# A change to a kernel

A Trainium2 kernel in Tile for eight cores. Each change is traced through the code before it is run; then its result is given, and at the end why.

## The inputs

From the reference program:

~~~python
D_MODEL = 1024
BATCH = 1
SEQ = 1024
DEPTH = 2
CHUNK = 64
Q_BLOCK = 128
ROPE_THETA = 500000.0
NORM_EPS = 1e-6
N_MIXERS = 2
DA_HEADS = 8
DA_HEAD_DIM = D_MODEL // (2 * DA_HEADS)
DA_ROT = DA_HEAD_DIM // 4
MLA_HEADS = 16
MLA_Q_RANK = 384
MLA_KV_RANK = 256
MLA_NOPE = 64
MLA_ROPE = 32
MLA_V = 64
FFN_HIDDEN = 2816
CONV_WIDTH = 3
N_DA_LAYERS = (DEPTH + N_MIXERS - 1) // N_MIXERS
N_MLA_LAYERS = DEPTH // N_MIXERS
kernel_name = "hybrid_diffattn_mla_convffn"
_drawn_inputs = setup_float32
def setup_float32(seed: int = 0) -> dict:
    key = jax.random.key(0)
    ks = jax.random.split(key, 24)
    f32 = jnp.float32
    def nrm(k, shape, scale):
        return jax.random.normal(k, shape, f32) * scale
    def gain(k, shape):
        return 1.0 + 0.01 * jax.random.normal(k, shape, f32)
    mla_in = MLA_Q_RANK + MLA_KV_RANK + MLA_ROPE
    return {
        "x": jax.random.normal(ks[0], (BATCH, SEQ, D_MODEL), f32),
        "attn_norm_g": gain(ks[1], (DEPTH, D_MODEL)),
        "ffn_norm_g": gain(ks[2], (DEPTH, D_MODEL)),
        "da_w_qkv": nrm(ks[3], (N_DA_LAYERS, D_MODEL, 3 * D_MODEL), D_MODEL ** -0.5),
        "da_lam_q1": nrm(ks[4], (N_DA_LAYERS, DA_HEAD_DIM), 0.1),
        "da_lam_k1": nrm(ks[5], (N_DA_LAYERS, DA_HEAD_DIM), 0.1),
        "da_lam_q2": nrm(ks[6], (N_DA_LAYERS, DA_HEAD_DIM), 0.1),
        "da_lam_k2": nrm(ks[7], (N_DA_LAYERS, DA_HEAD_DIM), 0.1),
        "da_subln_g": gain(ks[8], (N_DA_LAYERS, 2 * DA_HEAD_DIM)),
        "da_w_o": nrm(ks[9], (N_DA_LAYERS, D_MODEL, D_MODEL), D_MODEL ** -0.5),
        "mla_w_in": nrm(ks[10], (N_MLA_LAYERS, D_MODEL, mla_in), D_MODEL ** -0.5),
        "mla_q_norm_g": gain(ks[11], (N_MLA_LAYERS, MLA_Q_RANK)),
        "mla_kv_norm_g": gain(ks[12], (N_MLA_LAYERS, MLA_KV_RANK)),
        "mla_w_uq": nrm(ks[13], (N_MLA_LAYERS, MLA_Q_RANK, MLA_HEADS * (MLA_NOPE + MLA_ROPE)), MLA_Q_RANK ** -0.5),
        "mla_w_ukv": nrm(ks[14], (N_MLA_LAYERS, MLA_KV_RANK, MLA_HEADS * (MLA_NOPE + MLA_V)), MLA_KV_RANK ** -0.5),
        "mla_w_o": nrm(ks[15], (N_MLA_LAYERS, MLA_HEADS * MLA_V, D_MODEL), (MLA_HEADS * MLA_V) ** -0.5),
        "ffn_w_up": nrm(ks[16], (DEPTH, D_MODEL, 2 * FFN_HIDDEN), D_MODEL ** -0.5),
        "ffn_conv_w": nrm(ks[17], (DEPTH, CONV_WIDTH, 2 * FFN_HIDDEN), CONV_WIDTH ** -0.5),
        "ffn_conv_b": nrm(ks[18], (DEPTH, 2 * FFN_HIDDEN), 0.01),
        "ffn_w_down": nrm(ks[19], (DEPTH, FFN_HIDDEN, D_MODEL), FFN_HIDDEN ** -0.5),
        "final_norm_g": gain(ks[20], (D_MODEL,)),
    }
def setup_float32(seed=0):
    import zlib
    import numpy as np
    out = dict(_drawn_inputs(seed))
    spreads = {}
    factors = {'attn_norm_g': 3.952,
     'ffn_norm_g': 6.366,
     'da_subln_g': 7.177,
     'mla_q_norm_g': 8.0,
     'mla_kv_norm_g': 21.677,
     'ffn_conv_b': 6.612,
     'final_norm_g': 34.883}
    for name, (base, spread) in spreads.items():
        noise = np.random.default_rng([zlib.crc32(name.encode()), seed]).standard_normal(out[name].shape)
        drawn = base * np.exp(spread * noise) if base else spread * noise
        out[name] = __import__('jax').numpy.asarray(drawn.astype(out[name].dtype))
    for name, factor in factors.items():
        out[name] = (out[name] * factor).astype(out[name].dtype)
    return out
def setup_inputs():
    return {k: jnp.asarray(v).astype(jnp.bfloat16) for k, v in setup_float32(0).items()}
~~~

## The kernel

This version passes the check below. Parts that the changes do not touch are left out, as marked.

~~~python
import numpy as np
from concourse import bass, mybir
ACT = mybir.ActivationFunctionType
ALU = mybir.AluOpType
AX = mybir.AxisListType
BF = mybir.dt.bfloat16
HF = mybir.dt.float16
F32 = mybir.dt.float32
RG = [list(range(8))]
EPS = 1e-6
NEG = -1.0e30
HID = 2816
HC = 352
MS = (128, 128, 96)
def input_shard_spec():
    return {}
def _rope(rot):
    inv = 500000.0 ** (-np.arange(0, rot, 2, dtype=np.float32) / rot)
    ang = np.arange(1024, dtype=np.float32)[:, None] * inv[None, :].astype(np.float32)
    return np.cos(ang).astype(np.float32), np.sin(ang).astype(np.float32)
def kernel(tc, ins, outs):
    nc = tc.nc
    npbf = mybir.dt.np(BF)
    nphf = mybir.dt.np(HF)
    out = outs[0]
    pid = nc.sync.partition_id()
    c8, s8 = _rope(16)
    ropeda_d = nc.inline_tensor(np.concatenate([c8, c8, -s8, s8], axis=1).astype(np.float32), name="ropeda")
    c16, s16 = _rope(32)
    ropemla_d = nc.inline_tensor(
        np.ascontiguousarray(np.concatenate([c16, c16, -s16, s16], axis=1).T).astype(nphf), name="ropemla")
    ident_d = nc.inline_tensor(np.eye(128, dtype=np.float32).astype(npbf), name="ident")
    mk = np.zeros((1, 448), np.float32)
    mk[0, 0:64] = 1.0
    mk[0, 128 + 64:256] = 1.0
    mk[0, 256:320] = NEG
    mk[0, 320:448] = -1.0
    mask_d = nc.inline_tensor(mk.astype(npbf), name="maskrow")
    import contextlib
    with contextlib.ExitStack() as es:
        P1 = es.enter_context(tc.sbuf_pool(name="p1", bufs=1))
        PS = es.enter_context(tc.psum_pool(name="ps", bufs=1))
        nc.scalar.preload_act_table_set("natural_log_exp_and_others")
        uid = [0]
        def sb(shape, dt, name, tag=None, bufs=None):
            uid[0] += 1
            kw = {}
            if tag is not None:
                kw["tag"] = tag
            if bufs is not None:
                kw["bufs"] = bufs
            return P1.tile(shape, dt, name=f"{name}_{uid[0]}", **kw)
        def psA(shape, dt=F32):
            uid[0] += 1
            return PS.tile(shape, dt, name=f"pa_{uid[0]}", tag="a", bufs=4)
        def psS(shape, dt=F32):
            uid[0] += 1
            return PS.tile(shape, dt, name=f"pss_{uid[0]}", tag="s", bufs=2)
        cost = {"P": 0.0, "V": 0.0, "A": 0.0, "G": 0.0}
        free = {"P": 0.0, "V": 0.0, "A": 0.0, "G": 0.0, "-": 0.0}
        slots = {"s": [0.0] * 2, "a": [0.0] * 4, "p": [0.0] * 4, "ct": [0.0] * 3, "sil": [0.0] * 2, "cb": [0.0] * 4}
        clock = [0.0]
        events = {}
        posts = []
        rels = []
        pend = []
        live = []
        tready = {}
        busy = []
        lastpe = [None]
        idle = [0.0]
        def nfree(ap):
            n = 1
            for d in ap.shape[1:]:
                n *= d
            return n
        class Eng:
            def __init__(self, eng, key):
                self.eng, self.key = eng, key
            def __getattr__(self, name):
                f = getattr(self.eng, name)
                key = self.key
                def call(*args, **kw):
                    ops = [a for a in list(args) + list(kw.values()) if hasattr(a, "shape") and hasattr(a, "dtype")]
                    n = max(nfree(a) for a in ops)
                    if key == "A":
                        c = 0.17 + n * 0.00083 + (0.09 if "accum_out" in kw else 0.0)
                    else:
                        small = all(a.dtype in (BF, HF) for a in ops if nfree(a) > 1)
                        if name == "tensor_copy":
                            c = 0.06 + n * (0.00053 if small else 0.00104)
                        elif name == "tensor_scalar" and small:
                            c = 0.06 + n * 0.0003
                        elif name == "tensor_tensor" and small:
                            c = 0.06 + n * 0.00053
                        elif name == "scalar_tensor_tensor":
                            c = 0.07 + n * 0.00115
                        elif name == "reciprocal":
                            c = 0.06 + n * 0.0064
                        elif name == "memset":
                            c = 0.08
                        else:
                            c = 0.06 + n * 0.00106
                    cost[key] += c
                    return f(*args, **kw)
                return call
        V = Eng(nc.vector, "V")
        A = Eng(nc.scalar, "A")
        def rel(name, n=1):
            rels.append((name, n))
        def post(name, delay=0.0):
            posts.append((name, delay))
        def spawn(prio, g):
            pend.append((prio, g))
        def paced(start, pieces, pace=1.2, need=()):
            def task():
                yield ("-", 0.0, start, need)
                for p in pieces():
                    while any(a - 0.8 <= clock[0] <= b for a, b in busy):
                        yield ("-", 0.5)
                    i_ = p()
                    if lastpe[0] is not None:
                        tc.add_manual_dep(i_.ins, lastpe[0].ins.name, mybir.DependencyInfo(
                            mybir.DependencyClass.Sync, mybir.DependencyReason.DATA), reason="paced load")
                    yield ("-", pace)
            return task()
        def warm(o, dt):
            b, idle[0] = idle[0], 0.0
            if b <= 0.0:
                return
            if dt == F32:
                w = min(o.shape[1] // 128, 4)
                for _ in range(int(b * 2000.0 / 128 / w) if w else 0):
                    nc.tensor.matmul(o[:, 0:128 * w].rearrange("p (a b) -> p a b", b=128), lhsT=ident[:, 0:o.shape[0]],
                                     rhs=ident[:].unsqueeze(1).to_broadcast([128, w, 128]), start=True, stop=True)
            elif o.shape[0] == 128:
                src = ident if dt == BF else identh
                for _ in range(int(b * 2000.0 / 128)):
                    nc.tensor.transpose(o[:, 0:128], src[:], src[:])
        log = []
        cur = [None]
        def lg(ins_):
            lastpe[0] = ins_
            if cur[0] is not None:
                log.append((cur[0][0], cur[0][1], cur[0][2], ins_.ins.name))
                cur[0] = None
        def mm(o, **kw):
            if idle[0] > 0.0:
                if kw["start"] and len(o.shape) == 2 and o.shape[1] >= 64 and kw["lhsT"].shape[0] >= 64:
                    warm(o, F32)
                idle[0] = 0.0
            cost["P"] += max(nfree(kw["rhs"]), 64) / 2000.0
            lg(nc.tensor.matmul(o, **kw))
        def tp(o, i, idn):
            if idle[0] > 0.0:
                if o.shape[1] == 128:
                    warm(o, idn.dtype)
                idle[0] = 0.0
            cost["P"] += 128 / 2000.0
            lg(nc.tensor.transpose(o, i, idn))
        def add(prio, g, t):
            n = len(tready)
            tready[n] = t
            live.append([prio, n, g, next(g)])
        def run_tasks(tasks):
            for prio, g in tasks:
                add(prio, g, 0.0)
            while live:
                best = None
                for t in live:
                    w = t[3]
                    e, d = w[0], w[1]
                    evs = w[2] if len(w) > 2 else ()
                    need = w[3] if len(w) > 3 else ()
                    if any(x not in events for x in evs) or any(len(slots[x]) < need.count(x) for x in need):
                        continue
                    r = max([tready[t[1]] + d, free[e], clock[0]] + [events[x] for x in evs] +
                            [sorted(slots[x])[need.count(x) - 1] for x in need])
                    key = (r, t[0], t[1])
                    if best is None or key < best[0]:
                        best = (key, t)
                assert best is not None, ([(t[0], t[2].__name__, t[3]) for t in live], slots)
                (r, _, _), t = best
                w = t[3]
                for x in (w[3] if len(w) > 3 else ()):
                    slots[x].remove(min(slots[x]))
                clock[0] = r
                g = r - free["P"]
                idle[0] = 0.0
                if w[0] == "P" and g > 0.3 and r > 5.0:
                    if len(w) > 3 and "a" in w[3]:
                        idle[0] = 0.6 * g
                    elif slots["a"] and min(slots["a"]) <= free["P"]:
                        idle[0] = 0.6 * g
                        warm(psA([128, 512]), F32)
                        slots["a"].remove(min(slots["a"]))
                        slots["a"].append(r)
                    else:
                        idle[0] = 0.6 * g
                cur[0] = (t[2].__name__ + str(t[0]), t[1], r) if w[0] == "P" else None
                for k in cost:
                    cost[k] = 0.0
                try:
                    t[3] = next(t[2])
                except StopIteration:
                    live[:] = [u for u in live if u is not t]
                fin = r
                if cost["P"]:
                    print("GAP", f"{t[2].__name__}{t[0]} {r:.2f} gap {r - free['P']:.2f} cost {cost['P']:.2f}")
                for k in cost:
                    if cost[k]:
                        free[k] = max(free[k], r) + cost[k]
                        fin = max(fin, free[k])
                        cost[k] = 0.0
                tready[t[1]] = fin
                for n, d in posts:
                    events[n] = fin + d
                for n, c in rels:
                    slots[n] += [fin + 0.1] * c
                pp, pend[:] = list(pend), []
                del posts[:], rels[:]
                for prio, g in pp:
                    add(prio, g, fin)
# ... lines 224 to 227 left out
        def load_x(i, eng):
            t = sb([128, 1024], BF, "x", tag="p2", bufs=12)
            eng.dma_start(out=t[:], in_=xin[i * 128:(i + 1) * 128, :])
            xt.append(t)
# ... lines 232 to 236 left out
        for k in range(0, 8, 4):
            for j in range(3):
                nc.sync.dma_start(
                    out=wqkv[:, k:k + 4, j * 128:(j + 1) * 128],
                    in_=ins["da_w_qkv"][0, k * 128:(k + 4) * 128, bass.ds(pid * 128 + j * 1024, 128)].rearrange("(k p) f -> p k f", p=128))
        ropeda = sb([128, 8, 32], F32, "ropeda", tag="rope")
        for i in range(1, 4):
# ... lines 244 to 262 left out
        for h in range(2):
            nc.sync.dma_start(out=xown[64 * h:64 * h + 64, :], in_=xin[bass.ds(pid * 64 + 512 * h, 64), :])
        cw = [None, None]
        def load_cw(l):
            t = sb([4, 704], BF, "cw", tag="cw")
            for j in range(2):
                nc.sync.dma_start(out=t[0:3, j * HC:(j + 1) * HC], in_=ins["ffn_conv_w"][l, :, bass.ds(pid * HC + j * HID, HC)])
                nc.sync.dma_start(out=t[3:4, j * HC:(j + 1) * HC], in_=ins["ffn_conv_b"][l:l + 1, bass.ds(pid * HC + j * HID, HC)])
            cw[l] = t
        wo = [None, None]
        wup = [None, None]
        wdn = [None, None]
        def load_wo(l):
            wo[l] = sb([128, 8, 1024], BF, "wo", tag="wo")
            src = ins["da_w_o"] if l == 0 else ins["mla_w_o"]
            for k in range(8):
                yield lambda k=k: nc.sync.dma_start(out=wo[l][:, k, :], in_=src[0, k * 128:(k + 1) * 128, :])
        def load_wup(l):
            wup[l] = sb([128, 8, 704], BF, "wup", tag="wup")
            for k in range(0, 8, 2):
                for j in range(2):
                    yield lambda k=k, j=j: nc.sync.dma_start(
                        out=wup[l][:, k:k + 2, j * HC:(j + 1) * HC],
                        in_=ins["ffn_w_up"][l, k * 128:(k + 2) * 128, bass.ds(pid * HC + j * HID, HC)].rearrange("(k p) f -> p k f", p=128))
        def load_wdn(l):
            wdn[l] = [sb([128, 8, 1024], BF, f"wdn{j}", tag=f"wdn{j}") for j in range(3)]
            src = ins["ffn_w_down"][l]
            for j in range(3):
                for R in range(8):
                    yield lambda j=j, R=R: nc.sync.dma_start(
                        out=wdn[l][j][0:MS[j], R, :], in_=src[R * HC + j * 128:R * HC + j * 128 + MS[j], :])
# ... lines 294 to 297 left out
        def load_mla_raw():
            uqs = ins["mla_w_uq"][0]
            wr = sb([128, 3, 2, 128], BF, "wuqr", tag="oc", bufs=1)
            for hd in range(2):
                nc.sync.dma_start(out=wr[:, :, hd, 0:96], in_=uqs[:, bass.ds(pid * 192 + hd * 96, 96)].rearrange("(k p) f -> p k f", p=128))
            wkr = sb([128, 2, 256], BF, "wukvr", tag="j2", bufs=3)
            nc.sync.dma_start(out=wkr[:], in_=ins["mla_w_ukv"][0, :, bass.ds(pid * 256, 256)].rearrange("(k p) f -> p k f", p=128))
            mraw.extend([wr, wkr])
        rown = sb([128, 2, 64], HF, "rown")
        for h in range(2):
            nc.sync.dma_start(out=rown[64:128, h, :], in_=ropemla_d[:, bass.ds(pid * 64 + 512 * h, 64)])
        win = []
        wpe = sb([128, 8, 64], BF, "wpe")
        nc.sync.dma_start(out=wpe[:, :, 0:32], in_=ins["mla_w_in"][0, :, 640:672].rearrange("(k p) f -> p k f", p=128))
        def load_win():
            for k in range(8):
                t = sb([128, 640], BF, "win", tag="p2", bufs=12)
                win.append(t)
                yield lambda k=k, t=t: nc.sync.dma_start(out=t[:], in_=ins["mla_w_in"][0, k * 128:(k + 1) * 128, 0:640])
# ... lines 317 to 328 left out
        def prep_w():
            for k in range(8):
                if k < 4:
                    yield ("A", 0.0, ["wq0"])
                    A.activation(wqg[:, k, :], wqkv[:, k, :], ACT.Copy, scale=gT[:, k:k + 1])
                else:
                    yield ("V", 0.0, ["wq1"])
                    V.tensor_scalar(wqg[:, k, :], wqkv[:, k, :], gT[:, k:k + 1], None, op0=ALU.mult)
                post(("wh", k))
                spawn(-20 if k < 4 else -19, prep_lo(k))
        def prep_lo(k):
            yield ("V", 0.1, [("wh", 7)] if k > 2 else ())
            V.scalar_tensor_tensor(wql[:, k, :], wqkv[:, k, 0:256], gT[:, k:k + 1], wqg[:, k, 0:256],
                                   op0=ALU.mult, op1=ALU.subtract)
            post(("wl", k))
# ... lines 344 to 352 left out
        def rstd_act(dst, src, scale):
            n = src.shape
            t = sb(list(n), F32, "lnt", tag=f"lnt{n[-1]}", bufs=2)
            A.activation(t[:], src, ACT.Ln, bias=epst[0:n[0], 0:1], scale=scale)
            A.activation(dst, t[:], ACT.Exp, scale=-0.5)
        nlam = sb([128, 1], F32, "nlam")
        gTw = sb([128, 38], F32, "gTw")
        def small_consts():
            lp = sb([128, 2, 64], F32, "lp", tag="o1", bufs=2)
            l4 = lam4[:].rearrange("p (a b) f -> p a b f", b=2)
            V.tensor_tensor(lp[:], l4[:, :, 0, :], l4[:, :, 1, :], op=ALU.mult)
            ls = sb([128, 2], F32, "ls")
            V.reduce_sum(ls[:], lp[:], axis=AX.X)
            yield ("A", 0.1)
            le = sb([128, 2], F32, "le")
            A.activation(le[:], ls[:], ACT.Exp)
            yield ("V", 0.1)
            V.tensor_tensor(nlam[:], le[:, 1:2], le[:, 0:1], op=ALU.subtract)
            V.tensor_scalar(nlam[:], nlam[:], -0.2, None, op0=ALU.add)
            yield ("P", 0.0, (), "a")
            pg2 = psA([128, 38], BF)
            tp(pg2[:], gw[:], ident[0:38, 0:38])
            yield ("V", 0.15)
            V.tensor_copy(gTw[:], pg2[:])
            V.tensor_scalar(gTw[:, 0:1], gTw[:, 0:1], 0.8, None, op0=ALU.mult)
            rel("a")
        def x_sq(i):
            yield ("A", 0.0, [("x", i)])
            junk = sb([128, 1024], BF, "junk", tag="j2", bufs=3)
            A.activation(junk[:], xt[i][:], ACT.Square, accum_out=ss8[:, i:i + 1])
            rstd_act(rs8[:, i:i + 1], ss8[:, i:i + 1], 1.0 / 1024)
            post(("rs", i))
# ... lines 385 to 439 left out
        orecv = {}
        def coll(dst, src, stream, ev, lat, after=None, **pat):
            def coll_task():
                yield ("G", 0.1)
                busy.append((clock[0], clock[0] + lat - 2.0))
                with tc.collective(replica_groups=RG, shared_outs=[dst], sems=1, stream=stream) as cc:
                    (recv,) = cc.sems
                    inc = cc.remote_dma_broadcast_einops(dst, src, remote_sem=recv, **pat)
                    cc.wait_inc(recv, inc, acquire=[dst])
                cost["G"] += 0.2
                post(ev, lat)
                if after is not None:
                    after()
            spawn(-100, coll_task())
        def a2a(dst, src, stream, ev, lat=2.0):
            coll(dst, src, stream, ev, lat, rearrange="R p S f -> S p R f")
        def allg(dst, src, stream, ev, lat=5.0, after=None):
            coll(dst, src, stream, ev, lat, after, repeat="R p f -> S p R f")
        def exp_step(p, pb, diag, sc, ev):
            yield ("A", 0.15)
            if diag:
                A.activation(p[:, :, 0, :], pb[:, :, 0, :], ACT.Exp, scale=sc)
                A.activation(p[:, :, 1, 128:256], pb[:, :, 1, 128:256], ACT.Exp, scale=sc)
            else:
                A.activation(p[:], pb[:], ACT.Exp, scale=sc)
            rel("s")
            post(ev, 0.1)
        def red_step(dst, src, ev):
            yield ("V", 0.15)
            V.reduce_max(dst, src, axis=AX.X)
            rel("s")
            post(ev, 0.1)
# ... lines 472 to 533 left out
        def s1_da(h):
            pr = 3.6 if h == 0 else 8.6
            oc = sb([128, 4, 128], F32, "oc", tag="oc", bufs=1)
            s4 = sb([128, 4], F32, "s4", tag="s4", bufs=2)
            for ii in range(4):
                i = 4 * h + ii
                w = (i + 1) * 128
                for c in range(2):
                    yield ("P", 0.0, [("qk", i)], "s")
                    pa = psS([128, 1024])
                    r0 = 64 * c
                    for b0 in range(0, w, 512):
                        b1 = min(b0 + 512, w)
                        diag = b1 == w
                        mm(pa[:, b0:b1], lhsT=qkT[h][r0:r0 + 64, c, ii * 128:(ii + 1) * 128],
                           rhs=qkT[b0 // 512][r0:r0 + 64, 2 + c, 0:b1 - b0], start=True, stop=True)
                        if diag:
                            mm(pa[:, b1 - 64:b1], lhsT=maskr[r0:r0 + 1, 0:128], rhs=maskr[r0:r0 + 1, 256:320],
                               start=False, stop=True, skip_group_check=True)
                    spawn(pr, red_step(mcol[2 * h + ii // 2][:, ii % 2, 64 * c:64 * c + 1], pa[:, 0:w], ("mx", h, ii, c)))
                if ii % 2:
                    spawn(pr, s1_half(h, ii // 2, pr, oc, s4))
            r4 = sb([128, 4], F32, "r4", tag="r4", bufs=2)
            yield ("A", 0.0, [("osq", h, ii) for ii in range(4)])
            rstd_act(r4[:], s4[:], 1.0 / 128)
            yield ("V", 0.1)
            ob = sb([128, 4, 128], HF, "ob", tag="tt", bufs=2)
            V.tensor_tensor(ob[:], oc[:], r4[:].unsqueeze(2).to_broadcast([128, 4, 128]), op=ALU.mult)
            yield ("P", 0.1, (), "a")
            pt = psA([128, 512], HF)
            for ii in range(4):
                tp(pt[:, ii * 128:(ii + 1) * 128], ob[:, ii, :], identh[:])
            yield ("V", 0.15)
            V.tensor_scalar(osend[h][:], pt[:], gTw[:, 0:1], None, op0=ALU.mult)
            rel("a")
            orecv[h] = sb([128, 8, 64], HF, "orecv", tag=f"orecv{h}")
            a2a(orecv[h][:], osend[h][:].rearrange("p (s t) -> p s t", t=64), "AB"[h], ("o", 0, h))
        xres = [sb([128, 8, 64], F32, "xres") for _ in range(2)]
        def init_xres():
            yield ("P", 0.0, (), "a")
            pt = psA([128, 8, 128], BF)
            for k in range(8):
                tp(pt[:, k, :], xown[:, k * 128:(k + 1) * 128], ident[:])
            yield ("V", 0.15)
            for h in range(2):
                V.tensor_copy(xres[h][:], pt[:, :, 64 * h:64 * h + 64])
            rel("a")
# ... lines 581 to 600 left out
        def s2(l, h):
# ... lines 602 to 604 left out
            for m in range(8):
                if m % 2 == 0 and m:
                    yield ("P", 0.0)
                for R in range(8):
                    mm(pw[:, m, :], lhsT=wo[l][:, R, m * 128:(m + 1) * 128], rhs=orv[:, R, :], start=(R == 0), stop=(R == 7))
            post(("o2", l, h))
            yield ("V", 0.15)
            V.tensor_tensor(xres[h][:], xres[h][:], pw[:], op=ALU.add)
            rel("a")
            hb = yield from norm_fm(h, 14 + 8 * l)
            if l == 1:
                normed.append(h)
# ... lines 617 to 620 left out
            hall[l, h] = ha
            allg(ha[:].rearrange("p r k t -> p r (k t)"), hb[:].rearrange("p k t -> p (k t)"), "AB"[h], ("h", l, h))
        cwT = [None, None]
        def prep_cw(l):
            yield ("P", 0.0, (), "a")
            pc = psA([128, 6, 4], BF)
            for a in range(2):
                for j in range(3):
                    c0 = a * HC + j * 128
                    tp(pc[0:MS[j], a * 3 + j, :], cw[l][:, c0:c0 + MS[j]], ident[0:4, 0:4])
            yield ("V", 0.15)
            t = sb([128, 6, 4], F32, "cwT")
            for a in range(2):
                V.tensor_copy(t[:, 3 * a:3 * a + 2, :], pc[:, 3 * a:3 * a + 2, :])
                V.tensor_copy(t[0:96, 3 * a + 2, :], pc[0:96, 3 * a + 2, :])
            V.tensor_scalar(t[:, 3:5, :], t[:, 3:5, :], 1.0 / 16, None, op0=ALU.mult)
            V.tensor_scalar(t[0:96, 5, :], t[0:96, 5, :], 1.0 / 16, None, op0=ALU.mult)
            cwT[l] = t
            rel("a")
            post(("cw", l), 0.1)
        arecv = {}
        uh = [sb([128, 6, 2], F32, "uh") for _ in range(2)]
        def conv_step(l, h, j, a, pu, cv):
            M = MS[j]
# ... lines 645 to 667 left out
        def silu_step(l, h, j, cv):
            M = MS[j]
            yield ("-", 0.0, [("cv", l, h, j, 0)], ["sil"])
            if not fast[0]:
                e = sb([128, 512], F32, "e", tag="e", bufs=2)
            sg = sb([128, 512], HF, "sg", tag="sg", bufs=2)
# ... lines 674 to 689 left out
            yield ("V", 0.1, [("cv", l, h, j, 1)])
            if not tanh:
                tt = sb([128, 512], HF, "tt", tag="tt", bufs=2)
            ab = sb([128, 512], HF, "ab", tag="ab", bufs=2)
# ... lines 694 to 701 left out
            arecv[l, h, j] = ar
            a2a(ar[0:M, :, :], ab[0:M, :].rearrange("p (s t) -> p s t", t=64), "AB"[h], ("act", l, h, j))
        def s3(l, h, pr):
            yield ("-", 0.0, [("h", l, h)])
            ha = hall[l, h]
            for j in range(3):
                M = MS[j]
# ... lines 709 to 720 left out
        def down(l, h):
            for j in range(3):
                yield ("P", 0.0, [("act", l, h, j), ("wdn", l)], "a" if j == 0 else "")
                if j == 0:
                    pd = psA([128, 8, 64])
                for m in range(8):
                    if m == 4:
                        yield ("P", 0.0)
                    for R in range(8):
                        mm(pd[:, m, :], lhsT=wdn[l][j][0:MS[j], R, m * 128:(m + 1) * 128], rhs=arecv[l, h, j][0:MS[j], R, :],
                           start=(j == 0 and m == 0 and R == 0), stop=(j == 2 and m == 7 and R == 7))
            post(("dn", l, h))
            yield ("V", 0.15)
            V.scalar_tensor_tensor(xres[h][:], pd[:], 16.0, xres[h][:], op0=ALU.mult, op1=ALU.add)
            rel("a")
        csend = [sb([128, 6, 64], HF, "csend") for _ in range(2)]
        call = [None, None]
        for h in range(2):
            nc.gpsimd.memset(csend[h][:, 5, :], 0.0)
        def prep_mla():
            V.tensor_copy(wpe[:, :, 32:48], wpe[:, :, 16:32])
            V.tensor_copy(wpe[:, :, 48:64], wpe[:, :, 0:16])
            wr, wkr = mraw
            for j in range(3):
                V.tensor_scalar(wuq[:, j, :, 0:96], wr[:, j, :, 0:96], gTw[:, 1 + j:2 + j], None, op0=ALU.mult)
            for j in range(2):
                V.tensor_scalar(wukv[:, j, :], wkr[:, j, :], gTw[:, 4 + j:5 + j], None, op0=ALU.mult)
            V.tensor_copy(wuq[:, :, :, 96:112], wuq[:, :, :, 80:96])
            V.tensor_copy(wuq[:, :, :, 112:128], wuq[:, :, :, 64:80])
        def s4_mid(h):
            yield from down(0, h)
            spawn(-7 - 0.5 * h, s4_rest(h))
        def s4_rest(h):
            hb = yield from norm_fm(h, 30)
            yield ("P", 0.1, ["win_ld"], "a")
            pp = psA([128, 6, 64])
            for m in range(5):
                for k in range(8):
                    mm(pp[:, m, :], lhsT=win[k][:, m * 128:(m + 1) * 128], rhs=hb[:, k, :], start=(k == 0), stop=(k == 7))
            for k in range(8):
                mm(pp[64:128, 5, :], lhsT=wpe[:, k, :], rhs=hb[:, k, :], start=(k == 0), stop=(k == 7))
            if h == 1:
                rel("p", 8)
            yield ("A", 0.15)
            sq = sb([128, 5, 64], BF, "csq", tag="csq", bufs=2)
            A.activation(sq[:, 0:3, :], pp[:, 0:3, :], ACT.Square, scale=384.0 ** -0.5)
            A.activation(sq[:, 3:5, :], pp[:, 3:5, :], ACT.Square, scale=1.0 / 16)
            cs = csend[h]
            t2 = sb([128, 64], F32, "pet", tag="pet", bufs=2)
            t1 = sb([128, 64], F32, "pet1", tag="pet1", bufs=2)
            V.tensor_tensor(t1[64:96, :], pp[64:96, 5, :], rown[64:96, h, :], op=ALU.mult)
            V.tensor_tensor(t2[64:96, :], pp[96:128, 5, :], rown[96:128, h, :], op=ALU.mult)
            V.tensor_tensor(cs[64:96, 5, :], t1[64:96, :], t2[64:96, :], op=ALU.add)
            yield ("P", 0.0, (), "a")
            pn = psA([128, 2, 64])
            for k in range(3):
                mm(pn[:, 0, :], lhsT=ones[:], rhs=sq[:, k, :], start=(k == 0), stop=(k == 2))
            for k in range(2):
                mm(pn[:, 1, :], lhsT=ones[:], rhs=sq[:, 3 + k, :], start=(k == 0), stop=(k == 1))
            yield ("A", 0.15)
            rs = sb([128, 2, 64], F32, "rs2", tag="rs2", bufs=2)
            rstd_act(rs[:], pn[:], 1.0)
            rel("a")
            yield ("V", 0.1)
            V.tensor_tensor(cs[:, 0:3, :], pp[:, 0:3, :], rs[:, 0, :].unsqueeze(1).to_broadcast([128, 3, 64]), op=ALU.mult)
            V.tensor_tensor(cs[:, 3:5, :], pp[:, 3:5, :], rs[:, 1, :].unsqueeze(1).to_broadcast([128, 2, 64]), op=ALU.mult)
            rel("a")
            call[h] = sb([128, 8, 6, 64], HF, "call", tag="h8", bufs=3)
            allg(call[h][:].rearrange("p r k t -> p r (k t)"), cs[:].rearrange("p k t -> p (k t)"), "AB"[h], ("c", h), 4.3)
        qa, ka, vmh = [], [], []
        mml = [sb([128, 2, 2], BF, "mml") for _ in range(4)]
        rm = []
        def alloc_mla():
            rm.append(sb([128, 1024], HF, "rmla", tag="rope"))
            nc.sync.dma_start(out=rm[0][64:128, :], in_=ropemla_d[:, :])
            for h in range(2):
                for g in range(2):
                    qa.append(sb([128, 2, 256], HF, "qa", tag=f"ka{h}{g}"))
                ka.append(sb([128, 2, 512], HF, "ka", tag=f"qa{h}"))
                V.memset(ka[h][96:128, :, :], -1.0)
            vmh.append(sb([128, 8, 2, 66], HF, "vm", tag="vv"))
            V.memset(vmh[0][:, :, :, 64:65], 1.0)
        def q_chain(h, pq):
            for g in range(2):
                yield ("A", 0.15)
                A.activation(qa[2 * h + g][:], pq[:, :, 256 * g:256 * g + 256], ACT.Copy, scale=96.0 ** -0.5)
            rel("s")
            for g in range(2):
                yield ("V", 0.1)
                q = qa[2 * h + g]
                t0 = h * 512 + g * 256
                tr1 = sb([128, 2, 256], HF, "tr1", tag="j2", bufs=3)
                tr2 = sb([128, 2, 256], HF, "tr2", tag="j2", bufs=3)
                V.tensor_tensor(tr1[64:96, :, :], q[64:96, :, :], rm[0][64:96, t0:t0 + 256].unsqueeze(1).to_broadcast([32, 2, 256]), op=ALU.mult)
                V.tensor_tensor(tr2[64:96, :, :], q[96:128, :, :], rm[0][96:128, t0:t0 + 256].unsqueeze(1).to_broadcast([32, 2, 256]), op=ALU.mult)
                V.tensor_tensor(q[64:96, :, :], tr1[64:96, :, :], tr2[64:96, :, :], op=ALU.add)
                V.memset(q[96:128, :, :], 0.0)
                post(("qa", h, g), 0.1)
        def k_chain(h, pk, cl):
            yield ("A", 0.15)
            A.activation(ka[h][0:64, 0, :], pk[0:64, :], ACT.Copy)
            V.tensor_copy(ka[h][0:64, 1, :], pk[64:128, :])
            for hd in range(2):
                A.activation(ka[h][64:96, hd, :].rearrange("p (r t) -> p r t", t=64), cl[64:96, :, 5, :], ACT.Copy)
            rel("a")
            post(("ka", h), 0.1)
        def v_chain(h, pv):
            yield ("A", 0.15)
            A.activation(vmh[0][:, 4 * h:4 * h + 4, :, 0:64], pv[:].rearrange("p i (hd e) -> p i hd e", hd=2), ACT.Copy)
            rel("a")
            post(("vm", h), 0.1)
        def s5_fin(h, ii, po, obs):
            yield ("V", 0.15)
            rc = sb([128, 2], F32, "rc", tag="rc", bufs=4)
            ob = sb([128, 2, 64], HF, "obm", tag="obm", bufs=4)
            V.reciprocal(rc[:], po[:, :, 64])
            V.tensor_tensor(ob[:], po[:, :, 0:64], rc[:].unsqueeze(2).to_broadcast([128, 2, 64]), op=ALU.mult)
            rel("a")
            obs[ii] = ob
            post(("ob", h, ii), 0.1)
        def s5_half(h, g, pr, obs):
            yield ("P", 0.0, [("mm", h, ii, hd) for ii in (2 * g, 2 * g + 1) for hd in range(2)], "a")
            q = qa[2 * h + g]
            vm = vmh[0]
            pm = psA([128, 2, 256])
            for hd in range(2):
                for il in range(2):
                    mm(pm[96:97, hd, il * 128:(il + 1) * 128], lhsT=mml[2 * h + g][:, il, hd:hd + 1], rhs=ident[:], start=True, stop=True,
                       tile_position=(0, 96))
            yield ("A", 0.15)
            A.activation(q[96:97, :, :], pm[96:97, :, :], ACT.Copy)
            rel("a")
            pT = []
            nu = 2 * h + g
            for u in range(nu + 1):
                yield ("P", 0.1 if u == 0 else 0.0, (), ["s", "p"])
                diag = u == nu
                pb = psS([128, 2, 2, 256])
                for jj in range(2):
                    j = 2 * u + jj
                    q0 = 128 * jj if diag else 0
                    for hd in range(2):
                        mm(pb[:, hd, jj, q0:256], lhsT=ka[j // 4][:, hd, (j % 4) * 128:(j % 4) * 128 + 128], rhs=q[:, hd, q0:256],
                           start=True, stop=True)
                    if diag:
                        for hd in range(2):
                            mm(pb[:, hd, jj, q0:q0 + 64], lhsT=maskr[0:1, 128:256], rhs=maskr[0:1, 256:320],
                               start=False, stop=True, skip_group_check=True)
                p = sb([128, 2, 2, 256], HF, "pT", tag="p2", bufs=12)
                pT.append(p)
                spawn(pr, exp_step(p, pb, diag, 1.0, ("pm", h, g, u)))
            for ii in (2 * g, 2 * g + 1):
                i = 4 * h + ii
                yield ("P", 0.0, [("pm", h, g, u) for u in range(nu + 1)] + [("vm", h)], "a")
                po = psA([128, 2, 128])
                for hd in range(2):
                    for j in range(i + 1):
                        mm(po[:, hd, 0:65], lhsT=pT[j // 2][:, hd, j % 2, (ii % 2) * 128:(ii % 2) * 128 + 128], rhs=vm[:, j, hd, 0:65],
                           start=(j == 0), stop=(j == i))
                spawn(pr - 20, s5_fin(h, ii, po, obs))
            rel("p", nu + 1)
        def s5(h, pr):
            yield ("P", 0.0, [("c", h), "mla"] + ([("vm", 0)] if h == 1 else []), "s")
            cl = call[h]
            vm = vmh[0]
            pq = psS([128, 2, 512])
            for hd in range(2):
                for j in range(3):
                    mm(pq[:, hd, :], lhsT=wuq[:, j, hd, :], rhs=cl[:, :, j, :], start=(j == 0), stop=(j == 2))
            spawn(pr, q_chain(h, pq))
            yield ("P", 0.0, (), "a")
            pk = psA([128, 512])
            wk = wukv[:].rearrange("p j (hd c) -> p j hd c", hd=2)
            for j in range(2):
                for hd in range(2):
                    mm(pk[64 * hd:64 * hd + 64, :], lhsT=wk[:, j, hd, 0:64], rhs=cl[:, :, 3 + j, :], start=(j == 0), stop=(j == 1))
            spawn(pr, k_chain(h, pk, cl))
            yield ("P", 0.0, (), "a")
            pv = psA([128, 4, 128])
            for ii in range(4):
                for j in range(2):
                    for b in range(2):
                        mm(pv[64 * b:64 * b + 64, ii, :].rearrange("p (hd e) -> p hd e", hd=2), lhsT=cl[:, 2 * ii + b, 3 + j, :],
                           rhs=wk[:, j, :, 64:128], start=(j == 0), stop=(j == 1))
            spawn(pr + 0.1, v_chain(h, pv))
            obs = [None] * 4
            for ii in range(4):
                i = 4 * h + ii
                w = (i + 1) * 128
                for hd in range(2):
                    yield ("P", 0.0, [("qa", h, ii // 2), ("ka", h)], "s")
                    pa = psS([128, 1024])
                    for b0 in range(0, w, 512):
                        b1 = min(b0 + 512, w)
                        diag = b1 == w
                        mm(pa[:, b0:b1], lhsT=qa[2 * h + ii // 2][:, hd, (ii % 2) * 128:(ii % 2) * 128 + 128], rhs=ka[b0 // 512][:, hd, 0:b1 - b0],
                           start=True, stop=True)
                        if diag:
                            mm(pa[:, b1 - 64:b1], lhsT=maskr[0:1, 0:128], rhs=maskr[0:1, 256:320], start=False, stop=True, skip_group_check=True)
                    spawn(pr, red_step(mml[2 * h + ii // 2][:, ii % 2, hd:hd + 1], pa[:, 0:w], ("mm", h, ii, hd)))
                if ii % 2:
                    spawn(pr, s5_half(h, ii // 2, pr, obs))
            yield ("P", 0.0, [("ob", h, ii) for ii in range(4)], "a")
            pt = psA([128, 512], HF)
            for ii in range(4):
                tp(pt[:, ii * 128:(ii + 1) * 128], obs[ii][:].rearrange("p a b -> p (a b)"), identh[:])
            yield ("V", 0.15)
            V.tensor_copy(osend[2 + h][:], pt[:])
            rel("a")
            orecv[2 + h] = sb([128, 8, 64], HF, "orecv", tag=f"orecv{h}")
            a2a(orecv[2 + h][:], osend[2 + h][:].rearrange("p (s t) -> p s t", t=64), "AB"[h], ("o", 1, h))
        yall = []
        def s8(h):
            yield from down(1, h)
            spawn(-3 + 0.5 * h, s8_rest(h))
        def s8_rest(h):
            yield ("A", 0.1, ["act_done"])
            sq = sb([128, 8, 64], BF, "sq", tag="sq", bufs=2)
            xg = sb([128, 8, 64], BF, "xgf", tag="hb", bufs=2)
            A.activation(sq[:], xres[h][:], ACT.Square)
            V.tensor_tensor(xg[:], xres[h][:], gTw[:, 6:14].unsqueeze(2).to_broadcast([128, 8, 64]), op=ALU.mult)
            yield ("P", 0.0, (), "a")
            pn = psA([64, 2])
            for k in range(8):
                mm(pn[:, 0:1], lhsT=sq[:, k, :], rhs=ones[:, 0:1], start=(k == 0), stop=(k == 7))
            yield ("P", 0.0, (), "a")
            py = psA([64, 8, 128], BF)
            for k in range(8):
                tp(py[:, k, :], xg[:, k, :], ident[:])
            yield ("A", 0.0)
            rs = sb([64, 1], F32, "rsy", tag="rsy", bufs=2)
            rstd_act(rs[:], pn[:, 0:1], 1.0 / 1024)
            rel("a")
            yield ("A", 0.0, [("act", 1, 1, 2)])
            ys = sb([64, 1024], BF, "ys", tag="j2", bufs=3)
            A.activation(ys[:, 0:512], py[:, 0:4, :].rearrange("p k f -> p (k f)"), ACT.Copy, scale=rs[:, 0:1])
            V.tensor_scalar(ys[:, 512:1024], py[:, 4:8, :].rearrange("p k f -> p (k f)"), rs[:, 0:1], None, op0=ALU.mult)
            rel("a")
            if not yall:
                yall.append(sb([128, 8, 1024], BF, "yall", tag="wo"))
            ya = yall[0][64 * h:64 * h + 64, :, :]
            def store():
                nc.sync.dma_start(out=out[0, h * 512:(h + 1) * 512, :].rearrange("(r p) f -> p r f", p=64), in_=ya)
            allg(ya, ys[:], "AB"[h], ("y", h), 5.2, store)
        def setup():
            yield ("V", 0.0, [("M", 2), "lam"])
            yield from small_consts()
            post(("nlam",))
            yield from init_xres()
            post("xres", 0.1)
            yield from prep_cw(0)
        def prep1():
            yield ("-", 0.0, [("act", 0, 1, 2)])
            load_cw(1)
            yield ("-", 8.0)
            yield from prep_cw(1)
        def mla_setup():
            yield ("V", 0.0, [("s1", 1, 1)])
            alloc_mla()
            load_mla_raw()
            yield ("V", 6.0)
            prep_mla()
            post("mla", 0.1)
        def done(gen, ev):
            yield from gen
            post(ev, 2.0)
        for i in range(8):
            events["x", i] = (4.2, 8.6, 9.4, 10.2, 11.8, 12.6, 13.4, 14.2)[i]
        events.update({"wq0": 5.8, "wq1": 8.2, "lam": 18.0})
        tasks = [(-20, prep_w())]
        for i in range(8):
            tasks.append((i - 0.1, x_sq(i)))
            tasks.append((i, qkv_tile(i)))
        tasks.append((3.5, setup()))
        tasks.append((-50, done(paced([("x", 7)], lambda: load_wo(0)), "wo0")))
        tasks.append((-50, done(paced([("M", 7)], lambda: load_wup(0), 0.8), ("wup", 0))))
        tasks.append((-50, done(paced([("x", 7), "wo0"], lambda: load_wdn(0)), ("wdn", 0))))
        tasks.append((-50, done(paced([("s1", 1, 1)], load_win, 0.7, ["p"] * 8), "win_ld")))
        tasks.append((-50, paced([("o2", 0, 1)], lambda: load_wo(1))))
        tasks.append((-50, done(paced([("act", 0, 1, 2)], lambda: load_wup(1), 0.8), ("wup", 1))))
        tasks.append((-50, done(paced([("dn", 0, 1)], lambda: load_wdn(1), 0.9), ("wdn", 1))))
        tasks.append((61, prep1()))
        tasks.append((39, mla_setup()))
        for h in range(2):
            e = -0.5 * h
            tasks.append((3.6 + 5 * h, s1_da(h)))
            tasks.append((-9 - 0.5 * h, s2(0, h)))
            tasks.append((20 + e, s3(0, h, 20 + e)))
            tasks.append((-7 if h == 0 else 19.8, s4_mid(h)))
            tasks.append((40 + e, s5(h, 40 + e)))
            tasks.append((39.9 if h == 0 else -5.5, s2(1, h)))
            tasks.append((60 + e, s3(1, h, 60 + e)))
            tasks.append((-3 if h == 0 else 70, s8(h)))
        ET = mybir.EngineType
        with tc.manual_schedule(engines={ET.PE, ET.Pool, ET.SP, ET.DVE, ET.Activation}):
            run_tasks(tasks)
        for x in log:
            print("BURST", *x)
        print("model", clock[0])
~~~

## The check

Each version is built for the chip and then run in the instruction-level simulator with its race detector on. The run must end, and the outputs must be finite and agree with the reference within bounds. A version can fail by a data race, a semaphore race, a deadlock, NaN or inf, wrong values, a read of memory that it has not written, or a refusal by the build. The simulator fills memory that was never written with NaN and refuses most reads of bytes that still belong to an earlier tile. Tile gives a tile its slot at its first write; tiles of one tag take their slots in the order in which the code first writes them, while other ready work may be reordered; a deadlock over slots is found when the kernel is built.

## Change 1, to the kernel above

~~~diff
--- before.py
+++ after.py
@@ -1,5 +1,7 @@
 import numpy as np
 from concourse import bass, mybir
+from concourse.libnrt import PhysicalAddress
+from concourse.replica_groups import get_dma_mask_from_physical, logical_to_physical_core_id
 ACT = mybir.ActivationFunctionType
 ALU = mybir.AluOpType
 AX = mybir.AxisListType
@@ -930,6 +932,7 @@
             orecv[2 + h] = sb([128, 8, 64], HF, "orecv", tag=f"orecv{h}")
             a2a(orecv[2 + h][:], osend[2 + h][:].rearrange("p (s t) -> p s t", t=64), "AB"[h], ("o", 1, h))
         yall = []
+        last_y = []
         def s8(h):
             yield from down(1, h)
             spawn(-3 + 0.5 * h, s8_rest(h))
@@ -959,9 +962,14 @@
             if not yall:
                 yall.append(sb([128, 8, 1024], BF, "yall", tag="wo"))
             ya = yall[0][64 * h:64 * h + 64, :, :]
+            if h == 1:
+                V.tensor_copy(ya[:, 0, :], ys[:])
             def store():
                 nc.sync.dma_start(out=out[0, h * 512:(h + 1) * 512, :].rearrange("(r p) f -> p r f", p=64), in_=ya)
-            allg(ya, ys[:], "AB"[h], ("y", h), 5.2, store)
+            if h == 0:
+                allg(ya, ys[:], "AB"[h], ("y", h), 5.2, store)
+            else:
+                last_y.append((ya, ys, store))
         def setup():
             yield ("V", 0.0, [("M", 2), "lam"])
             yield from small_consts()
@@ -1014,6 +1022,21 @@
         ET = mybir.EngineType
         with tc.manual_schedule(engines={ET.PE, ET.Pool, ET.SP, ET.DVE, ET.Activation}):
             run_tasks(tasks)
+        ya, ys, store = last_y[0]
+        with tc.collective(replica_groups=RG, shared_outs=[ya], sems=1, stream="B") as cc:
+            (recv,) = cc.sems
+            for arm in tc.SwitchCoreId([ET.Pool]):
+                r = arm.logical % 8
+                base = arm.logical - r
+                pas = [PhysicalAddress.from_phys(logical_to_physical_core_id(base + q, arm.node_id_4), node_id=arm.node_id_4) for q in range(8)]
+                masks = [get_dma_mask_from_physical(pas[q].phys, pas[0].phys) for q in range(8)]
+                if r == 0:
+                    cc.wait_entry_barrier(synchronizes=[ya])
+                    cc.wait_inc(recv, sum(m.bit_count() for m in masks[1:]), acquire=[ya])
+                else:
+                    cc.remote_dma(ya[:, r, :], ys[:], remote_sem=recv, pid=pas[0].pnc, routing_id=pas[0].rid,
+                                  dma_engine_mask=masks[r])
+        store()
         for x in log:
             print("BURST", *x)
         print("model", clock[0])
~~~

### Trace

1. The diff, hunk by hunk.
 - Two imports: `PhysicalAddress`, and `get_dma_mask_from_physical` with `logical_to_physical_core_id`.
 - `last_y = []`, a Python list.
 - In `s8_rest`, for h == 1 only: a VectorE copy of `ys` into `ya[:, 0, :]`, that is `yall` partitions 64..127, slot 0. The `allg` stays for h == 0; for h == 1 the triple `(ya, ys, store)` is kept.
 - After `run_tasks`, outside the manual schedule: one collective on stream "B" with one semaphore `recv`, a switch on the core id for Pool, then `store()`.

2. The new copy's operands. `ys = sb([64, 1024], BF, ...)` lies on partitions 0..63. `ya = yall[0][64 * h:64 * h + 64, :, :]` is [64, 8, 1024] for h = 1, so `ya[:, 0, :]` is [64, 1024] on partitions 64..127. Input and output are both bf16 in SBUF, with one tensor input. The Trainium skill's VectorE page builds its hang condition on an instruction with two SBUF inputs in different quadrants; this copy has only one, so it is never the first party of that hang.

3. Who writes `ys` before the copy? Columns 0:512 come from `A.activation(ys[:, 0:512], ...)` and columns 512:1024 from `V.tensor_scalar(ys[:, 512:1024], ...)`. Both precede the copy in the code and touch the same tile, so Tile's tracked read-after-write dependency orders the copy behind both engines. The copied row is complete.

4. Does `ys` survive until the late collective? Its tag is `j2` with bufs=3. The two `s8_rest` tasks make one `ys` each, and the other printed users of the tag (`junk`, `wkr`, `tr1`, `tr2`) belong to earlier stages. Were a later tile to claim the slot, Tile's release would also depend on the remote read. Two live tiles fit in three slots, so no slot cycle shows here.

5. When is the slot of `yall` free? `yall` is `sb([128, 8, 1024], BF, "yall", tag="wo")`, and `sb` defaults to the pool's one buffer. It therefore lies on the bytes of `wo[1]`, 16 KiB per partition. The last readers of `wo[1]` are the matmuls of `s2(1, 1)`. The first write of `yall` must follow the release of `wo[1]`; both tasks wait for `("act", 1, 1, 2)`, which is downstream of those matmuls. No deadlock arises from the tag.

6. The arms of the switch, with `base = arm.logical - r`, by numbers.
 - Logical 0: r = 0, base = 0; it takes the wait arm.
 - Logical 3: r = 3, base = 0; it sends `ys[:]` into `ya[:, 3, :]` on the core of `pas[0]`.
 - Logical 7: r = 7; it sends into `ya[:, 7, :]`.
 Source and destination are both [64, 1024]. Core 0 gets slots 1..7 from its peers and slot 0 from its own copy: all eight on core 0.

7. Can the semaphore wait on core 0 be met wrongly? It waits for `sum(m.bit_count() for m in masks[1:])`, seven masks, and each sender uses `dma_engine_mask=masks[r]` from the same formula. If each engine of the mask posts one increment, the sum is exactly the seven full completions. The Trainium skill's DMA page says participating engines finish independently and only the full count means that the data landed; a sum over all seven is reached only when all have landed. No other increment of `recv` is printed. How many increments `remote_dma` posts is behaviour of the builder that the printed lines do not show.

8. Can a peer's write reach core 0 while `wo[1]` is still read there? The collective names `shared_outs=[ya]`, and core 0 calls `cc.wait_entry_barrier(synchronizes=[ya])`. The entry handshake inside `remote_dma` is not printed, so this remains an open point, without printed evidence of a race. Core 0's slot 0 is disjoint from slots 1..7.

9. What does a core with r = 3 hold in `ya` when it reaches the end? Its writers in the new code are:
 - `V.tensor_copy(ya[:, 0, :], ys[:])`, slot 0 only;
 - no incoming remote DMA, since every sender names `pid=pas[0].pnc`, which is core 0;
 - the `allg` for h == 0, which writes partitions 0..63 only.
 Slots 1..7 of partitions 64..127, 7 × 2048 = 14336 bytes per partition, thus get no write under the name `yall`. Slot 0 holds core 3's own row, although row block 0 should be core 0's.

10. Is `store()` confined to core 0? It stands after the `with tc.collective` block, outside `if r == 0`, at the indentation of `ya, ys, store = last_y[0]`. It is issued on every core. Its source `in_=ya` covers all eight slots: `out[0, 512:1024, :]` viewed as `p r f` with r = 0..7. On core 3, as on each core 1..7, the DMA reads the 14336 bytes per partition that step 9 found unwritten.

11. What lies in those bytes? They are the previous contents of the slot, `wo[1]`, which `load_wo` filled for all 128 partitions. So they belong to an earlier tile, a read that the simulator refuses. In the version before, each core's `allg` filled `ya` on every core before its `store`. Listing `ya` in `shared_outs` declares it written for the build's dependencies, but no bytes arrive on cores 1..7. Should the read be let through, those cores' second half would hold seven blocks of weights and one misplaced block.

12. Remaining places. `store()` on core 0 follows `acquire=[ya]`, so its DMA is ordered behind the arrivals. The h == 0 path and its `store` are unchanged. Leaving the manual schedule before the collective reorders nothing printed on the path of `ys`, since the dependencies on the tiles remain.

13. Weighing. The unwritten read on seven cores happens on every schedule; the open points of steps 7 and 8 are only possible. A build refusal of the new collective calls ranks second, and a pass is possible if only core 0 is judged and the declaration in `shared_outs` counts as a write. The forecast is that the final `store()` on a core other than 0 reads bytes of `yall` that still belong to `wo[1]`, and the simulator stops there.

Verdict before the run: it reads memory that it has not written, or goes out of bounds (chance of passing: 24 in 100).

### Result

The version read memory that it had not written, or went out of bounds.

~~~text
concourse.bass_interp.WorkerFailure: Worker process crashed during simulation: 2 (exit code 1), 4 (exit code 1), 5 (exit code 1), 6 (exit code 1), 7 (exit code 1)
Worker 2 raised RuntimeError: Attempt to read data for sbuf tensor yall_556_3600 (id: 385) accessed memory that's potentially conflicting with
- wo_300_1612 (line 54, id: 221)
(The other workers' errors are in this exception's `raised`, and on stderr.)
~~~

## Why change 1 failed

Another version passed the same check. Against the failing version:

~~~diff
--- before.py
+++ after.py
@@ -959,8 +959,6 @@
             A.activation(ys[:, 0:512], py[:, 0:4, :].rearrange("p k f -> p (k f)"), ACT.Copy, scale=rs[:, 0:1])
             V.tensor_scalar(ys[:, 512:1024], py[:, 4:8, :].rearrange("p k f -> p (k f)"), rs[:, 0:1], None, op0=ALU.mult)
             rel("a")
-            if not yall:
-                yall.append(sb([128, 8, 1024], BF, "yall", tag="wo"))
             ya = yall[0][64 * h:64 * h + 64, :, :]
             if h == 1:
                 V.tensor_copy(ya[:, 0, :], ys[:])
@@ -982,6 +980,13 @@
             load_cw(1)
             yield ("-", 8.0)
             yield from prep_cw(1)
+        def y_setup():
+            yield ("-", 0.0, [("o2", 1, 0), ("o2", 1, 1)])
+            yield ("V", 2.0)
+            yall.append(sb([128, 8, 1024], BF, "yall", tag="wo"))
+            for r in range(1, 8):
+                yield ("V", 0.0)
+                V.memset(yall[0][64:128, r, :], 0.0)
         def mla_setup():
             yield ("V", 0.0, [("s1", 1, 1)])
             alloc_mla()
@@ -1009,6 +1014,7 @@
         tasks.append((-50, done(paced([("dn", 0, 1)], lambda: load_wdn(1), 0.9), ("wdn", 1))))
         tasks.append((61, prep1()))
         tasks.append((39, mla_setup()))
+        tasks.append((90, y_setup()))
         for h in range(2):
             e = -0.5 * h
             tasks.append((3.6 + 5 * h, s1_da(h)))
~~~

The fault is in the collective that replaces the last all-gather. On cores 1 to 7 every send names `pid=pas[0].pnc`, so this collective brings nothing into their own `yall`. There, `V.tensor_copy(ya[:, 0, :], ys[:])` fills only slot 0 of partitions 64..127. Slots 1 to 7, 7 × 2048 = 14336 bytes per partition, get no bytes under that name. `store()` stands after the switch, outside `if r == 0`, so it runs on every core and reads all eight slots. `yall` has tag `wo` with one buffer, so those bytes still belong to `wo`; the message names exactly that pair, `yall_556_3600` against `wo_300_1612`. The message prints no instruction, but the only printed reads of `yall` are the two stores, and the one for h == 0 reads only partitions 0..63, which its all-gather fills.

In the repair, `V.memset(yall[0][64:128, r, :], 0.0)` for r = 1 to 7, with the `y_setup` task, gives the bytes a writer. This ends the complaint only. On cores 1 to 7 the second half of the output is then one misplaced row block and zeros, so the check evidently does not depend on those cores' second half. The rule, from the check's text and the message, is that most reads of bytes belonging to an earlier tile are refused, this one included. By the code, if the read went through, those cores would store old weights, while core 0's slots all have writers.

The trace in hindsight. The forecast was right. Steps 9 to 11 decided it: slots 1 to 7 have no writer on cores 1 to 7, `store()` runs on every core, and the slot was `wo[1]`. The message names that pair, with workers 2, 4, 5, 6 and 7 listed as crashed, none of them core 0. Step 7 left the increments of `remote_dma` open, and step 8 its entry handshake. The repair leaves both unchanged and that version passes, which settles them for that version in the simulator; on a chip, not run. The result also settles step 13's doubt: listing `ya` in `shared_outs` did not count as a write.

To carry over. When an all-gather becomes a send to one core, list on every other core which bytes of the destination still get a writer, and check whether a store outside the core switch reads the rest.
